# A change to a kernel

A Trainium2 kernel in raw Bass. Each change is traced through the code before it is run; then its result is given, and at the end why.

## The inputs

From the reference program:

~~~python
D_MODEL = 1024
BATCH = 1
SEQ = 256
DEPTH = 2
DEC_BATCH = 8
DEC_SEQ = 16
PAST_LEN = 128
CHUNK = 64
Q_BLOCK = 128
EPS = 1e-6
N_MOD = 6
POOL_GROUPS = 4
POOL_GDIM = 64
POOL_WIDTH = POOL_GROUPS * POOL_GDIM
POOL_WINDOWS = (2, 4, 8, 16)
POOL_HIST = max(POOL_WINDOWS) - 1
GMLP_GROUPS = 4
GMLP_GDIM = 64
GMLP_WIDTH = GMLP_GROUPS * GMLP_GDIM
GMLP_CHUNK = 128
ATT_HEADS = 4
ATT_QK_DIM = 64
ATT_V_DIM = 128
ATT_QK_WIDTH = ATT_HEADS * 2 * ATT_QK_DIM
ATT_WIDTH = ATT_HEADS * ATT_V_DIM
MIX_WIDTH = POOL_WIDTH + GMLP_WIDTH + ATT_WIDTH
IN_WIDTH = POOL_WIDTH + 2 * GMLP_WIDTH + 2 * ATT_QK_WIDTH + ATT_WIDTH
SPLIT_POINTS = (POOL_WIDTH, POOL_WIDTH + GMLP_WIDTH, POOL_WIDTH + 2 * GMLP_WIDTH,
                POOL_WIDTH + 2 * GMLP_WIDTH + ATT_QK_WIDTH,
                POOL_WIDTH + 2 * GMLP_WIDTH + 2 * ATT_QK_WIDTH)
REL_BUCKETS = 32
REL_MAX_DIST = 128
PEER_HEADS = 8
PEER_NKEYS = 128
PEER_EXPERTS = PEER_NKEYS * PEER_NKEYS
PEER_HALF = 128
PEER_TOPK = 16
def setup_inputs(seed: int = 0) -> dict:
    key = jax.random.key(seed)
    ks = jax.random.split(key, 32)
    f32 = jnp.float32
    D = D_MODEL
    def nrm(k, shape, s):
        return jax.random.normal(k, shape, f32) * s
    return {
        'x_prompt': nrm(ks[0], (BATCH, SEQ, D), 1.0),
        'x_sample': nrm(ks[1], (DEC_BATCH, DEC_SEQ, D), 1.0),
        'c_prompt': nrm(ks[2], (BATCH, D), 1.0),
        'c_sample': nrm(ks[3], (DEC_BATCH, D), 1.0),
        'cache_k': nrm(ks[4], (DEPTH, DEC_BATCH, PAST_LEN, ATT_HEADS, 2 * ATT_QK_DIM), 1.0),
        'cache_v': nrm(ks[5], (DEPTH, DEC_BATCH, PAST_LEN, ATT_HEADS, ATT_V_DIM), 1.0),
        'state_pool': nrm(ks[6], (DEPTH, DEC_BATCH, POOL_HIST, POOL_WIDTH), 1.0),
        'rel_bias': nrm(ks[7], (REL_BUCKETS, ATT_HEADS), 0.2),
        'w_ada': nrm(ks[8], (DEPTH, D, N_MOD * D), 0.5 * D ** -0.5),
        'b_ada': nrm(ks[9], (DEPTH, N_MOD * D), 0.02),
        'g_norm': 1.0 + nrm(ks[10], (DEPTH, 2, D), 0.05),
        'w_in': nrm(ks[11], (DEPTH, D, IN_WIDTH), D ** -0.5),
        'w_out': nrm(ks[12], (DEPTH, MIX_WIDTH, D), MIX_WIDTH ** -0.5),
        'w_pool': nrm(ks[13], (DEPTH, POOL_GROUPS, POOL_GDIM, POOL_GDIM), POOL_GDIM ** -0.5),
        's_pool': 1.0 + nrm(ks[14], (DEPTH, POOL_WIDTH), 0.1),
        'g_gv': 1.0 + nrm(ks[15], (DEPTH, GMLP_WIDTH), 0.05),
        'w_s': nrm(ks[16], (DEPTH, GMLP_GROUPS, GMLP_CHUNK, GMLP_CHUNK), GMLP_CHUNK ** -0.5),
        'b_s': 1.0 + nrm(ks[17], (DEPTH, GMLP_GROUPS, GMLP_CHUNK), 0.1),
        'g_qk': 1.0 + nrm(ks[18], (DEPTH, 2, ATT_QK_DIM), 0.05),
        'lam_vecs': nrm(ks[19], (DEPTH, 4, ATT_QK_DIM), 0.1),
        'g_sub': 1.0 + nrm(ks[20], (DEPTH, ATT_WIDTH), 0.05),
        'w_pq': nrm(ks[21], (DEPTH, D, PEER_HEADS * PEER_QDIM), D ** -0.5),
        'sub_keys': nrm(ks[22], (DEPTH, PEER_HEADS, 2, PEER_NKEYS, PEER_HALF), PEER_HALF ** -0.5),
        'u_tab': nrm(ks[23], (DEPTH, PEER_EXPERTS, D), D ** -0.5),
        'v_tab': nrm(ks[24], (DEPTH, PEER_EXPERTS, D), PEER_HEADS ** -0.5),
    }
def setup_inputs(seed=0):
    import zlib
    import numpy as np
    out = dict(_drawn_inputs(seed))
    spreads = {}
    factors = {'s_pool': 2.756, 'lam_vecs': 5.106, 'g_sub': 4.292, 'b_s': 3.014}
    for name, (base, spread) in spreads.items():
        noise = np.random.default_rng([zlib.crc32(name.encode()), seed]).standard_normal(out[name].shape)
        drawn = base * np.exp(spread * noise) if base else spread * noise
        out[name] = __import__('jax').numpy.asarray(drawn.astype(out[name].dtype))
    for name, factor in factors.items():
        out[name] = (out[name] * factor).astype(out[name].dtype)
    return out
~~~

## The kernel

This version passes the check below. Parts that the changes do not touch are left out, as marked.

~~~python
import math
from contextlib import ExitStack
import numpy as np
import concourse.bass as bass
from concourse import mybir
F32 = mybir.dt.float32
BF16 = mybir.dt.bfloat16
U32 = mybir.dt.uint32
ALU = mybir.AluOpType
ACT = mybir.ActivationFunctionType
AX = mybir.AxisListType
DEPTH, D, P = 2, 1024, 128
SEQ, NB, NS, PAST = 256, 8, 16, 128
# ... lines 14 to 17 left out
SEG = HIST + NS
NMOD = 6
C9 = 1 + NB
H = 4
CHUNK = 64
PH, TOPK, NKEY = 8, 16, 128
NEG = -1e30
BUCKETS = 32
DIST = 512
UNITS = 2 * DEPTH
WIDE = (P, SEQ)
NT = tuple(WIDE[n % 2] // P for n in range(UNITS))
T0 = tuple(sum(NT[:n]) for n in range(UNITS + 1))
TILES = T0[UNITS]
PARTS_OF = (2,) + (1,) * (TILES - 1)
EP0 = tuple(sum(PARTS_OF[:t]) for t in range(TILES + 1))
LINE = (NB * SEG, HIST + SEQ)
C_ID, C_ONE, C_BLK, C_MP, C_MS, C_IOTA, C_SEL, C_CNT = 0, 128, 256, 384, 512, 640, 768, 804
C_EPS = C_CNT + 2 * SEQ + 2
C_N = C_EPS + 1
# ... lines 38 to 49 left out
WSLOT = KD * P + NKEY
NWR = 4
MAPS = H * P + 2 * 64
ROUNDS = (((0, 4, 3, 5), (4, 8, 7, 9)), ((0, 2, 1, 3), (2, 4, 3, 5), (4, 6, 5, 7), (6, 8, 7, 9)))
R0 = tuple(sum(len(ROUNDS[m % 2]) for m in range(n)) for n in range(UNITS + 1))
TURNS = (2, 1, 2)
TR0 = tuple(sum(TURNS[m % 3] for m in range(t)) for t in range(TILES + 1))
LBANK = (5, 6, 4)
TBANK = ((4, 6), (4,), (6, 4))
PVBANK = (5, 5, 6)
OUTS = tuple(4 * n for n in range(UNITS + 1))
NR = 18
QUAD = 32
NFULL = 4 * 16
NCAND = NFULL + 12 * 4
NBATCH = P // 4
LAG = 16
HEAD = 104
def rows(kind, t, a, b):
# ... lines 69 to 105 stand in the diff
ADA_N = ADA_G * KD
ADA_W = 4 * 512
ADA_SP = 6
ADA_BUF = 7
ADA_LATE = (38, 39)
# ... lines 111 to 118 left out
ADA_TURN = [sum(ADA_SLOT[y] == ADA_SLOT[x] for y in range(ADA_SP, x + 1)) for x in range(ADA_N)]
FLIP_AT = {11 + f: (f,) for f in range(6)}
def build(nc, a, o):
    ctx = ExitStack()
    with ctx:
        here = [(nc.sbuf_base + 63) // 64 * 64]
        def at(name, shape, off, dt=F32):
            return nc.alloc_sbuf_tensor_at(name, [P] + shape, dt, offset=off)
# ... lines 127 to 129 left out
        def own(name, shape, dt=F32):
            return at(name, shape, room(int(np.prod(shape)) * (2 if dt == BF16 else 4)), dt)
        cst = own("cst", [C_N])
        par = [own(f"par{l}", [Q_N]) for l in range(DEPTH)]
        xg = [own(f"x{g}", [KD, WIDE[g]]) for g in range(2)]
        hg = [own(f"h{g}", [KD, WIDE[g]]) for g in range(2)]
        mods = [own(f"mods{l}", [NMOD * KD, C9]) for l in range(DEPTH)]
        keys = (2 * P, P, 2 * P)
        bias = [own(f"bias{k}", [H, keys[k]]) for k in range(3)]
        zaE = [own(f"zaE{g}", [2, LINE[g]]) for g in range(2)]
        lam = own("lam", [4 + 128])
        st = own("st", [160])
        resid = own("resid", [P])
        iob = own("iob", [TOPK], BF16)
        eU = [own(f"eU{s}", [P], U32) for s in range(3)]
        eV = [own(f"eV{s}", [P], U32) for s in range(3)]
        adot = [own(f"adot{s}", [P]) for s in range(3)]
        gate = [own(f"gate{s}", [P]) for s in range(3)]
        eF = own("eF", [P])
        cT = own("cT", [KD, 32])
# ... lines 150 to 155 stand in the diff
        X1, X2 = W + 16384, W + 24576
        qkT = [at(f"qkT{g}", [2 * H, WIDE[g]], W) for g in range(2)]
        vtok = [at(f"vtok{g}", [g + 1, 512], W + 8192) for g in range(2)]
        zv = [at(f"zv{g}", [g + 1, 256], W + (10240, 12288)[g]) for g in range(2)]
        zuT = [at(f"zuT{g}", [2, WIDE[g]], W + (11264, 14336)[g]) for g in range(2)]
# ... lines 161 to 193 left out
        half = [PH // 2, TOPK]
# ... lines 195 to 209 left out
        ysb = [hg[g][:].rearrange("p k n -> p (k n)")[:, 0:D] for g in range(2)]
        assert here[0] <= nc.sbuf_usable_end, (here[0], nc.sbuf_usable_end)
        ps = ctx.enter_context(nc.psum_tensor("ps", [P, 8, 512], F32))
        line_d = nc.dram_tensor("bias_line", (H, DIST), F32, kind="Internal").ap()
        def sem(name):
            return ctx.enter_context(nc.semaphore(name))
        def sems(name, n):
            return [sem(f"{name}{s}") for s in range(n)]
        ld_first, ld_const, ld_x, ld_hist, ld_bias, st_line, st_out = (sem(n) for n in ("ld_first", "ld_const", "ld_x", "ld_hist", "ld_bias", "st_line", "st_out"))
        ld_ada, ld_adp, ld_w, ld_r = sems("ld_ada", ADA_SP), sems("ld_adp", ADA_BUF), sems("ld_w", NWR), sems("ld_r", NR)
        silu_done, adm_pe, adm_ev, ada_tr, mods_done = (sem(n) for n in ("silu_done", "adm_pe", "adm_ev", "ada_tr", "mods_done"))
        flip_pe, flip_ev, line_pe, line_ev, bias_init, bias_done = (
            sem(n) for n in ("flip_pe", "flip_ev", "line_pe", "line_ev", "bias_init", "bias_done"))
        dve_chain = sem("dve_chain")
        sq_done, ss_pe, ms_done, rt_done, h_done, x_done = (
            sem(n) for n in ("sq_done", "ss_pe", "ms_done", "rt_done", "h_done", "x_done"))
        z_pe, z_ev = sem("z_pe"), sem("z_ev")
        qksq, qkss, qkms, qkrt, qk_done = (sem(n) for n in ("qksq", "qkss", "qkms", "qkrt", "qk_done"))
        pool_d, pool_pe, pool_ev = sem("pool_d"), sem("pool_pe"), sem("pool_ev")
        ws_done, vms_done, vrt_done, vn_done, gm_pe, gm_done = (
            sem(n) for n in ("ws_done", "vms_done", "vrt_done", "vn_done", "gm_pe", "gm_done"))
        lamdot, lamexp, qpad_done, apad_zero = sem("lamdot"), sem("lamexp"), sem("qpad_done"), sem("apad_zero")
        hist_zero, hist_in, hist_out, xn_done = (sem(n) for n in ("hist_zero", "hist_in", "hist_out", "xn_done"))
        lg_pe, mk_done, mx_done, exp_done, a_done, tr_pe, tr_ev, pv_pe = (
            sem(n) for n in ("lg_pe", "mk_done", "mx_done", "exp_done", "a_done", "tr_pe", "tr_ev", "pv_pe"))
        past_pe, past_ev, vln_done = sem("past_pe"), sem("past_ev"), sem("vln_done")
        osq, oss, oms, ort, o_done, wo_pe = (sem(n) for n in ("osq", "oss", "oms", "ort", "o_done", "wo_pe"))
        q2_pe, q2_ev, sc_pe, sc_ev = sem("q2_pe"), sem("q2_ev"), sem("sc_pe"), sem("sc_ev")
        tvs_done, texp_done, eu_done, ef_pe, ev_done, sel_done = (
# ... lines 239 to 245 stand in the diff
            def step(ins, s):
                ins.then_inc(s, 1)
                count[s.name] = count.get(s.name, 0) + 1
                eng.wait_ge(s, count[s.name])
            return step
        hist_s = [zaE[0][:, c, :].rearrange("p (b s) -> p b s", b=NB) for c in range(2)]
        def streams(x):
            return x.rearrange("p (b s) -> p b s", b=NB)
        def chunk(n, kind, i):
            return wring[W_AT[n, kind, i] % NWR]
# ... lines 256 to 261 stand in the diff
            elif kind == "maps":
                eng.wait_ge(gm_pe, n + 1)
            elif kind == "ck":
                eng.wait_ge(lg_pe, 4 * T0[n + 1])
            elif kind == "cv":
                eng.wait_ge(past_pe, n // 2 + 1)
            elif kind == "out":
                eng.wait_ge(wo_pe, KD * n + i + 1)
            else:
                eng.wait_ge(sc_pe, 2 * PH * n + i + 1)
        @block.sync
        def _(sp):
            sp.dma_start(cT[:], a["cT"]).then_inc(ld_first, 16)
            sp.dma_start(cst[:], a["cst"]).then_inc(ld_first, 16)
# ... lines 276 to 289 left out
            def load_w(n, kind, i):
# ... lines 291 to 294 left out
                src = {"z": "win", "maps": "maps", "ck": "ckT", "cv": "cv", "out": "wout", "pq": "wpq"}[kind]
                src = a[src][n // 2, n % 2] if kind == "maps" else a[src][n // 2, i]
                sp.dma_start(dst[:, 0:src.shape[-1]], src).then_inc(ld_w[w % NWR], 16)
# ... lines 298 to 311 left out
            for n in range(UNITS):
# ... lines 313 to 318 left out
                if n == 1:
                    sp.wait_ge(o_done, T0[2])
                    sp.dma_start(hin[:], a["spT"][1]).then_inc(ld_hist, 16)
            for g in range(2):
                sp.wait_ge(y_add, T0[UNITS - 1 + g])
# ... lines 324 to 326 left out
        def _(g):
            g.memset(brev[0][:, :, P:2 * P], NEG).then_inc(bias_init, 1)
            def toeplitz(k, q0, nq, k0, nk, first):
                src = bass.AP(line_d.tensor, DIST // 2 + first - (nq - 1), [[1, nq], [DIST, H], [1, nk]])
                g.dma_start(brev[k][q0:q0 + nq, :, k0:k0 + nk], src).then_inc(ld_bias, 16)
# ... lines 332 to 343 left out
                    g.wait_ge(adm_pe, ADA_PREV[x] + 1)
                g.dma_start(wada[ADA_SLOT[x]][:], a["wada"][x // KD, x % KD]).then_inc(ld_adp[ADA_SLOT[x]], 16)
            g.wait_ge(flip_pe, 6)
            g.wait_ge(adm_pe, ADA_N)
            for p, (kind, n) in enumerate(ORDER):
# ... lines 349 to 369 stand in the diff
            def copy(dst, src, **k):
                return act.activation(dst, src, ACT.Copy, **k)
            def rsqrt(dst, src, size, taken):
                step(act.activation(dst, src, ACT.Ln, bias=cst[:, C_EPS:C_EPS + 1], scale=1.0 / size), taken)
                return act.activation(dst, dst, ACT.Exp, scale=-0.5)
# ... lines 375 to 378 left out
            step(copy(line[0:H, :], ps[0:H, 7, :]), line_ev)
            act.dma_start(line_d, line[0:H, :]).then_inc(st_line, 16)
            def ada_copy(x):
# ... lines 382 to 384 left out
                act.wait_ge(adm_pe, x + 1)
                if m >= 2:
                    act.wait_ge(ada_tr, m - 1)
                copy(mpart[m % 2][:], ps[:, 2 + m % 2, :]).then_inc(adm_ev, 1)
            ada_copy(KD - 1)
# ... lines 390 to 395 stand in the diff
                        gelu(GELU_AT[p])
                    if p in WT_AT:
                        diagonals(WT_AT[p])
                at_[0] = max(at_[0], to)
            def tick(n, k):
                gathers(tick_at(n, k))
                if n == 0:
                    for x in ADA_AT.get(k, ()):
# ... lines 404 to 407 left out
            def clear():
                act.wait_ge(hist_zero, 1)
                act.wait_ge(sel_done, 1)
                copy(Wd[:].rearrange("p q m -> p (q m)"), zaE[1][:, 0, 0:1].broadcast_to([P, P * QUAD])).then_inc(wd_zero, 1)
            def gelu(t):
                act.wait_ge(u_dot, (t + 1) * P)
# ... lines 414 to 433 stand in the diff
                if n and w == 0:
                    act.wait_ge(h_done, 4 * n)
                rsqrt(rs[:, 0:WIDE[g]], ps[:, 6, 0:WIDE[g]], D, ms_done).then_inc(rt_done, 1)
                if g:
                    m = mods[l]
                    for k in range(KD):
                        act.wait_ge(xn_done, 4 * l + 2 * w + k // 4 + 1)
                        ins = act.activation(hg[1][:, k, :], hg[1][:, k, :], ACT.Identity, bias=m[:, 3 * w * KD + k, 0:1], scale=m[:, (3 * w + 1) * KD + k, 0:1])
                        if k % 4 == 3:
                            ins.then_inc(h_done, 1)
            def front(n):
                g, l = n % 2, n // 2
                N, x, h = WIDE[g], xg[g], hg[g]
                tiles = range(T0[n], T0[n + 1])
                if n != 1:
                    tick(n, T_NORM)
                if n > 1:
                    act.wait_ge(sel_done, T0[n])
                if l:
                    act.wait_ge(y_add, T0[n - 1])
# ... lines 454 to 509 left out
                for c in range(2):
                    scale = par[l][:, Q_SP + c:Q_SP + c + 1]
                    src = ps[:, 6, c * SEQ:c * SEQ + SEQ]
                    if g == 0:
                        src = ps[:, 6, c * SEQ:c * SEQ + NB * SEG].rearrange("p (b s) -> p b s", b=NB)[:, :, 0:NS]
# ... lines 515 to 528 left out
                for i, t in enumerate(tiles):
                    tick(n, T_TURN + i)
                    k = t % 3
                    if k == 0:
                        act.wait_ge(apad_zero, l + 1)
                        for b in range(2):
                            act.wait_ge(tr_pe, TR0[t] + b + 1)
                            hs = slice(2 * b, 2 * b + 2)
                            src = ps[:, TBANK[0][b], :].rearrange("p (h k q) -> p h k q", h=2, k=2)
# ... lines 538 to 540 left out
                            copy(aT[:, hs, 1, :], src[:, :, 1, :]).then_inc(tr_ev, 1)
                        act.wait_ge(past_pe, l + 1)
                        copy(o_past[:], ps[:, 4, :]).then_inc(past_ev, 1)
                    elif k == 1:
                        act.wait_ge(tr_pe, TR0[t] + 1)
                        copy(aT[:, :, 0, :], ps[:, 4, :].rearrange("p (h q) -> p h q", h=H)).then_inc(tr_ev, 1)
                    else:
                        for b in range(2):
# ... lines 549 to 551 left out
                            copy(aT[:, 2 * b:2 * b + 2].rearrange("p h k q -> p (h k q)"), ps[:, TBANK[2][b], :]).then_inc(tr_ev, 1)
# ... lines 553 to 569 left out
                def scores_out(u):
                    act.wait_ge(sc_pe, 2 * PH * n + u + 1)
                    for i in range(NT[n]):
                        ins = copy(picking(n)[0][i][:, u, :], ps[:, 6, i * P:(i + 1) * P])
                    ins.then_inc(sc_ev, 1)
                for u in range(2 * PH):
# ... lines 576 to 579 left out
                    copy(q2[u % 2][n == 0][:, 0:N], ps[:, 4 + u % 2, 0:N]).then_inc(q2_ev, 1)
# ... lines 581 to 586 left out
                    if n == 0 and u in ADA_PQ:
                        ada_copy(ADA_PQ[u])
                scores_out(2 * PH - 1)
                if n:
                    for i, t in enumerate(tiles):
# ... lines 592 to 605 stand in the diff
            front(2)
            gathers(RES_OF[2] + 1)
            front(3)
            gathers(END + 1)
        @block.vector
        def _(dve):
            step = counted(dve)
            chain = dve_chain
            tt, ts, stt, red = nc.vector.tensor_tensor, nc.vector.tensor_scalar, nc.vector.scalar_tensor_tensor, nc.vector.tensor_reduce
            recip = nc.vector.reciprocal
            dve.wait_ge(ld_first, 16 * 4)
            step(nc.vector.tensor_copy(iob[:], cst[:, C_IOTA:C_IOTA + TOPK]), chain)
            step(nc.vector.memset(zaE[1][:, :, 0:HIST], 0.0), hist_zero)
            def modulation(m):
# ... lines 620 to 622 left out
                src = ps[:, 7, 0:4 * 4 * C9].rearrange("p (c q e) -> p q c e", c=4, q=4)
                for i in range(2):
# ... lines 625 to 628 left out
                    ins = tt(dst, src[:, 2 * i:2 * i + 2], bada, ALU.add)
                    if j % 3 == 1:
                        step(ins, chain)
                        gn = par[l][:, Q_GN + j // 3 * KD:Q_GN + (j // 3 + 1) * KD].unsqueeze(2).broadcast_to([P, KD, C9])
                        ins = stt(mods[l][:, rows_, :], mods[l][:, rows_, :], 1.0, gn, ALU.add, ALU.mult)
                    step(ins, mods_done)
            modulation(0)
            def bias_part(f):
                k, half = f // 2, f % 2
                dve.wait_ge(flip_pe, f + 1)
                step(nc.vector.tensor_copy(bias[k][:, 2 * half:2 * half + 2, :].rearrange("p h k -> p (h k)"), ps[:, 7, 0:2 * keys[k]]), flip_ev)
                if f == 5:
                    nc.vector.memset(bias[1][0:CHUNK, :, CHUNK:P], NEG)
                    step(nc.vector.memset(bias[2][0:CHUNK, :, P + CHUNK:2 * P], NEG), bias_done)
            at_ = [0]
            def gathers(to):
# ... lines 645 to 654 stand in the diff
                if n == 0:
                    if k in SPREAD_AT:
                        modulation(SPREAD_AT[k])
                    for f in FLIP_AT.get(k, ()):
                        bias_part(f)
            def dot(p):
                n = ORDER[p][1]
# ... lines 662 to 672 stand in the diff
                m = mods[t // 3]
                row = 5 * KD
                x = xg[int(t % 3 > 0)]
# ... lines 676 to 682 stand in the diff
                y = ysb[0].rearrange("p (k b s) -> p k b s", k=KD, b=NB)
                src = ps[:, 2:4, :].rearrange("p v (k b s) -> p (v k) b s", k=4, b=NB)
                step(tt(y, src, m[:, row:row + KD, 1:C9].unsqueeze(3).broadcast_to([P, KD, NB, NS]), ALU.mult), chain)
                step(tt(x[:].rearrange("p k n -> p (k n)"), x[:].rearrange("p k n -> p (k n)"), ysb[0], ALU.add), y_add)
            def spread(m, g, row, k0, k1):
                if g:
                    return m[:, row + k0:row + k1, 0:1].broadcast_to([P, k1 - k0, SEQ])
                return m[:, row + k0:row + k1, 1:C9].unsqueeze(3).broadcast_to([P, k1 - k0, NB, NS])
            def prompt_norm(n, w):
# ... lines 692 to 695 left out
                for k in (0, 4):
                    tt(hg[1][:, k:k + 4, :], xg[1][:, k:k + 4, :], r.unsqueeze(1).broadcast_to([P, 4, SEQ]), ALU.mult).then_inc(xn_done, 1)
            def front(n):
                g, l = n % 2, n // 2
                N, x, h = WIDE[g], xg[g], hg[g]
                tiles = range(T0[n], T0[n + 1])
# ... lines 702 to 793 left out
                def gmlp():
                    dve.wait_ge(gm_pe, n + 1)
                    reps, wide = ((NB, NS), (2, P))[g]
                    for c in range(2):
                        bs = pl[:, Q_BS + c * P:Q_BS + c * P + wide].unsqueeze(1).broadcast_to([P, reps, wide])
                        src = ps[:, 4, c * N:(c + 1) * N].rearrange("p (n i) -> p n i", n=reps)
# ... lines 800 to 802 left out
                for i, t in enumerate(tiles):
# ... lines 804 to 810 left out
                    for e in range(4):
                        dve.wait_ge(lg_pe, 4 * t + e + 1)
                        src = ps[:, LBANK[(4 * i + e) % 3], 0:2 * keys[k]].rearrange("p (h k) -> p h k", h=2)
# ... lines 814 to 833 left out
                row = 2 * KD
                for c in range(KD):
                    tick(n, T_OUT + c)
                    dve.wait_ge(wo_pe, KD * n + c + 1)
                    src = ps[:, 4 + c % 2, 0:N]
# ... lines 839 to 888 left out
            def experts(n, i, t, part):
                l = n // 2
                size = PH // PARTS_OF[t]
                hs = slice(part * size, (part + 1) * size)
                js = slice(part * 2 * size, (part + 1) * 2 * size)
                ks = slice(part * size * TOPK, (part + 1) * size * TOPK)
# ... lines 895 to 928 left out
                step(tt(tv[:, hs], tv[:, hs], top.unsqueeze(2).broadcast_to([P, size, TOPK]), ALU.subtract), tvs_done)
                lo = slice(0, size)
                ts(ta[:, lo], ti[:, hs], 4, None, ALU.logical_shift_right)
                ts(tb[:, lo], ti[:, hs], 2, None, ALU.logical_shift_right)
                step(nc.vector.tensor_copy(tif[:, lo], ti[:, hs]), chain)
                ts(taf[:, lo], ta[:, lo], 1.0, None, ALU.mult)
                step(ts(tbf[:, lo], tb[:, lo], 1.0, -12.0, ALU.mult, ALU.add), chain)
                ts(below[:, lo], tif[:, lo], float(NFULL), None, ALU.is_ge)
                step(tt(taf[:, lo], taf[:, lo], tbf[:, lo], ALU.max), chain)
                step(stt(tif[:, lo], taf[:, lo], -16.0, tif[:, lo], ALU.mult, ALU.add), chain)
                step(ts(tbf[:, lo], taf[:, lo], 12.0, -48.0, ALU.mult, ALU.add), chain)
                step(tt(tbf[:, lo], tbf[:, lo], below[:, lo], ALU.mult), chain)
                step(tt(tbf[:, lo], tbf[:, lo], tif[:, lo], ALU.add), chain)
                sh = sif[:, js].rearrange("p (h j) k -> p h j k", j=2)
                io = iob[:].unsqueeze(1).broadcast_to([P, wide, TOPK])
                e4 = eq[:, 0:size]
                e3 = e4.rearrange("p h a b -> p (h a) b")
                for j, pos in enumerate((taf, tbf)):
                    if j:
                        between(7)
# ... lines 949 to 958 stand in the diff
                step(red(top, tv[:, hs], AX.X, ALU.add), chain)
                step(recip(top, top), chain)
                ins = tt(gate[t % 3][:, ks].rearrange("p (h k) -> p h k", h=size), tv[:, hs], top.unsqueeze(2).broadcast_to([P, size, TOPK]), ALU.mult)
                step(ins, sel_done if part + 1 == PARTS_OF[t] else chain)
            front(0)
            front(1)
            gathers(RES_OF[0] + 1)
            front(2)
            gathers(RES_OF[2] + 1)
            front(3)
            gathers(END + 1)
        @block.tensor
        def _(pe):
            mm = nc.tensor.matmul
            idn = cst[:, C_ID:C_ID + P]
            ones = cst[:, C_ONE:C_ONE + P]
            blk = cst[:, C_BLK:C_BLK + P]
            sel = cst[:, C_SEL:C_SEL + 4 * C9]
            pe.wait_ge(ld_first, 16 * 4)
            mm(ps[0:H, 7, :], relb[0:BUCKETS, :], oneh[0:BUCKETS, :], start=True, stop=True).then_inc(line_pe, 1)
# ... lines 979 to 991 left out
            def spread(m):
# ... lines 993 to 998 left out
                for c in range(4):
                    ins = mm(ps[:, 7, c * 4 * C9:(c + 1) * 4 * C9], mpart[m % 2][:, c * P:(c + 1) * P], sel, start=True, stop=True)
# ... lines 1001 to 1004 left out
            def turn_bias(f):
                k, half = f // 2, f % 2
# ... lines 1007 to 1009 left out
                if f:
                    pe.wait_ge(flip_ev, f)
                src = brev[k][:, 2 * half:2 * half + 2, :].rearrange("p h k -> p (h k)")
                mm(ps[:, 7, 0:2 * keys[k]], flip[:, int(k == 0), :], src, start=True, stop=True).then_inc(flip_pe, 1)
            at_ = [0]
# ... lines 1015 to 1025 stand in the diff
                at_[0] = max(at_[0], to)
            def tick(n, k):
                gathers(tick_at(n, k))
                if n == 0:
                    if k in SPREAD_AT:
                        spread(SPREAD_AT[k])
                    for x in ADA_AT.get(k, ()):
                        product(x)
                    for f in FLIP_AT.get(k, ()):
                        turn_bias(f)
            def tokens(t):
                if t:
                    pe.wait_ge(u_dot, t * P)
                g = int(t % 3 > 0)
                cols = slice((t % 3 - 1) * P * g, (t % 3 - 1) * P * g + P)
                for k in range(KD):
                    ins = nc.tensor.transpose(ps[:, k // 4, k % 4 * P:(k % 4 + 1) * P], hg[g][:, k, cols], idn)
                ins.then_inc(htok_pe, 1)
            def turn_indices(t):
                pe.wait_ge(eu_done, EP0[t + 1])
                if t == 0:
                    pe.wait_ge(mods_done, DEPTH * NMOD)
                if turned[0]:
                    pe.wait_ge(ev_done, turned[0])
                if turned[1]:
                    pe.wait_ge(wd_done, turned[1])
# ... lines 1052 to 1081 stand in the diff
                N, h = WIDE[g], hg[g]
                tiles = range(T0[n], T0[n + 1])
                def square_sum(k):
                    ins = mm(ps[:, 6, 0:N], ones, sq[g][:, k, :], start=(k == 0), stop=(k == KD - 1))
                    if k == KD - 1:
                        ins.then_inc(ss_pe, 1)
                def weight(kind, i, k):
                    return chunk(n, kind, i)[:, k * P:(k + 1) * P]
# ... lines 1090 to 1096 left out
                for u in range(ZN):
                    tick(n, T_Z + u)
                    if n == 1 and u == 5:
                        turn_indices(0)
# ... lines 1101 to 1143 left out
                def logits(i, t):
                    k = t % 3
                    for e in range(4):
# ... lines 1147 to 1154 left out
                        else:
                            pe.wait_ge(mk_done, 4 * T0[n] + f - 2)
                        j, pair = e // 2, e % 2
# ... lines 1158 to 1180 left out
                def turn(i, t):
                    k = t % 3
                    pe.wait_ge(a_done, t + 1)
                    pe.wait_ge(mk_done, 4 * T0[n + 1])
# ... lines 1185 to 1220 left out
                for i, t in enumerate(tiles):
# ... lines 1222 to 1225 left out
                    mm(ps[:, 4, :], ones, o_sq[t % 3][:], start=True, stop=True).then_inc(oss, 1)
                for c in range(KD):
                    tick(n, T_OUT + c)
                    if c == 0:
                        pe.wait_ge(oms, T0[n + 1])
# ... lines 1231 to 1233 left out
                    for k in range(KD):
                        if c == 0 and k == 4:
                            pe.wait_ge(o_done, T0[n + 1])
# ... lines 1237 to 1253 left out
                for u in range(2 * PH):
# ... lines 1255 to 1258 left out
                    for k in range(KD):
                        if u == 0:
                            pe.wait_ge(h_done, 4 * n + 2 + k // 4 + 1)
                        ins = mm(ps[:, 4 + u % 2, 0:N], weight("pq", u, k), h[:, k, :], start=(k == 0), stop=(k == KD - 1))
# ... lines 1263 to 1267 left out
                    if n == 0 and u == 3:
                        tokens(0)
                scores(2 * PH - 1)
                if n == 0:
                    spread(ADA_G - 1)
                if n:
# ... lines 1274 to 1280 stand in the diff
            front(2)
            gathers(RES_OF[2] + 1)
            front(3)
            gathers(END + 1)
def buckets():
    r = np.arange(-DIST // 2, DIST // 2)
    n = np.abs(r)
    large = np.minimum(15, 8 + np.floor(2 * np.log2(np.maximum(n, 8) / 8) + 1e-9).astype(int))
    bucket = np.where(r > 0, 16, 0) + np.where(n < 8, n, large)
    return (bucket[None, :] == np.arange(BUCKETS)[:, None]).astype(np.float32)
def constants():
    c = np.zeros((P, C_N), np.float32)
    i = np.arange(P)
    c[:, C_ID:C_ID + P] = np.eye(P)
# ... lines 1295 to 1299 left out
    q = np.arange(4 * C9)
# ... lines 1301 to 1311 left out
    return np.stack([f128, f16], axis=1).astype(np.float32)
def kernel(x_prompt, x_sample, c_prompt, c_sample, cache_k, cache_v, state_pool, rel_bias, w_ada, b_ada,
# ... lines 1314 to 1317 left out
    A = np.asarray
    con = np.ascontiguousarray
# ... lines 1320 to 1323 left out
    small = [
# ... lines 1325 to 1327 left out
        np.tile(A(g_qk).transpose(0, 2, 1), (1, 2, 1)),
        A(g_sub).reshape(DEPTH, H, P).transpose(0, 2, 1),
        np.repeat(A(b_s).reshape(DEPTH, 2, 2, P), 64, axis=2).transpose(0, 2, 1, 3).reshape(DEPTH, P, 2 * P),
# ... lines 1331 to 1333 left out
    ws = A(w_s).transpose(0, 3, 1, 2)
    wss = np.tile(A(w_s)[:, :, :NS, :NS].transpose(0, 3, 1, 2), (1, NB, 1, NB))
    wpool = A(w_pool).reshape(DEPTH, 2, P, 64).transpose(0, 2, 1, 3).reshape(DEPTH, P, 128)
    maps = np.stack([np.concatenate([v.reshape(DEPTH, P, H * P), wpool], axis=2) for v in (wss, ws)], axis=1)
    sk = A(sub_keys).reshape(DEPTH, 2 * PH, NKEY, P).transpose(0, 1, 3, 2)
    given = {
        "x0": con(A(x_sample).reshape(NB * NS, KD, P).transpose(2, 1, 0)),
        "x1": con(A(x_prompt).reshape(SEQ, KD, P).transpose(2, 1, 0)),
        "cT": con(np.pad(c, ((0, 32 - C9), (0, 0))).reshape(32, KD, P).transpose(2, 1, 0)),
        "cst": constants(),
        "flip": flips(),
        "oneh": buckets(),
        "rel_bias": A(rel_bias),
        "par": con(np.concatenate(small, axis=2)),
        "wada": con(A(w_ada).reshape(DEPTH, KD, P, ADA_G // DEPTH, ADA_W).transpose(0, 3, 1, 2, 4).reshape(ADA_G, KD, P, ADA_W)),
        "win": con(columns(w_in, ZG)),
        "maps": con(maps),
        "wout": con(columns(w_out, [P * n for n in range(KD)])),
        "wpq": con(np.concatenate([columns(w_pq, [P * n for n in range(2 * PH)]), sk], axis=3)),
# ... lines 1353 to 1360 stand in the diff
        wanted |= {f"y{g}": (P, KD, WIDE[g]), f"v{g}": (DEPTH, P, g + 1, H * P), f"k{g}": (DEPTH, P, H, WIDE[g])}
    nc = bacc.Bacc("TRN2", target_bir_lowering=False, num_devices=1)
    ins = {n: nc.dram_tensor(f"in_{n}", v.shape, F32, kind="ExternalInput").ap() for n, v in given.items()}
    outs = {n: nc.dram_tensor(f"out_{n}", s, F32, kind="ExternalOutput").ap() for n, s in wanted.items()}
    build(nc, ins, outs)
    got = run_bass_kernel_spmd(nc, [{f"in_{n}": v for n, v in given.items()}], core_ids=[0]).results[0]
    r = {n: np.asarray(got[f"out_{n}"]) for n in wanted}
    y = [r[f"y{g}"].transpose(2, 1, 0).reshape(WIDE[g], D) for g in range(2)]
    v = [r[f"v{g}"].transpose(0, 2, 1, 3).reshape(DEPTH, WIDE[g], H, P) for g in range(2)]
    k = [r[f"k{g}"].transpose(0, 3, 2, 1) for g in range(2)]
    ps_ = r["pool0"].reshape(DEPTH, P, 2, NB, HIST).transpose(0, 3, 4, 2, 1).reshape(DEPTH, NB, HIST, 256)
    pp = r["pool1"].transpose(0, 3, 1, 2).reshape(DEPTH, 1, HIST, 256)
    return (con(y[1].reshape(1, SEQ, D)), con(y[0].reshape(NB, NS, D)),
            con(k[1].reshape(DEPTH, 1, SEQ, H, P)), con(v[1].reshape(DEPTH, 1, SEQ, H, P)),
            con(pp), con(k[0].reshape(DEPTH, NB, NS, H, P)),
            con(v[0].reshape(DEPTH, NB, NS, H, P)), con(ps_),
            con(r["gv"].reshape(DEPTH, NB, NS, 256)))
~~~

## The check

Each version is built for the chip and then run in the instruction-level simulator with its race detector on. The run must end, and the outputs must be finite and agree with the reference within bounds. A version can fail by a data race, a semaphore race, a deadlock, NaN or inf, wrong values, a read of memory that it has not written, or a refusal by the build. The simulator fills memory that was never written with NaN and refuses most reads of bytes that still belong to an earlier tile.

## Change 1, to the kernel above

~~~diff
--- before.py
+++ after.py
@@ -69,37 +69,52 @@
     return [(kind, t * P + i) for i in range(a, b)]
 def mixed(x, y):
     return [e for pair in zip(x, y) for e in pair]
+FUSED = (4, 5)
+TURNED = tuple(t for t in range(TILES) if t not in FUSED)
+TI = {t: i for i, t in enumerate(TURNED)}
+FI = {t: i for i, t in enumerate(FUSED)}
+NDG = 3
 ORDER = []
 for _l in range(DEPTH):
     _t = 3 * _l
-    _h = (HEAD, P)[_l]
-    ORDER += rows("u", _t, (P - HEAD) * _l, P) + rows("v", _t, 0, _h) + mixed(rows("v", _t, _h, P), rows("u", _t + 1, 0, P - _h))
-    ORDER += rows("u", _t + 1, P - _h, P) + rows("u", _t + 2, 0, LAG) + mixed(rows("u", _t + 2, LAG, P), rows("v", _t + 1, 0, P - LAG))
+    if _l:
+        ORDER += rows("u", _t, P - HEAD, P) + rows("v", _t, 0, P) + rows("f", _t + 1, 0, P) + rows("f", _t + 2, 0, P)
+        continue
+    ORDER += rows("u", _t, 0, P) + rows("v", _t, 0, HEAD) + mixed(rows("v", _t, HEAD, P), rows("u", _t + 1, 0, P - HEAD))
+    ORDER += rows("u", _t + 1, P - HEAD, P) + rows("u", _t + 2, 0, LAG) + mixed(rows("u", _t + 2, LAG, P), rows("v", _t + 1, 0, P - LAG))
     ORDER += rows("v", _t + 1, P - LAG, P)
-    if _l + 1 < DEPTH:
-        ORDER += rows("v", _t + 2, 0, HEAD) + mixed(rows("v", _t + 2, HEAD, P), rows("u", _t + 3, 0, P - HEAD))
-    else:
-        ORDER += rows("v", _t + 2, 0, P)
+    ORDER += rows("v", _t + 2, 0, HEAD) + mixed(rows("v", _t + 2, HEAD, P), rows("u", _t + 3, 0, P - HEAD))
 END = len(ORDER)
 AT = {e: p for p, e in enumerate(ORDER)}
-TOK_AT = {AT["u", t * P]: t for t in range(TILES)}
-GELU_AT = {AT["u", t * P + P - 1] + 1: t for t in range(TILES)}
-WT_AT = {AT["v", t * P]: t for t in range(TILES)}
-OUT_AT = {AT["v", t * P + P - 1] + 1: t for t in range(TILES)}
+FIRST_OF = {t: AT["f" if t in FUSED else "u", t * P] for t in range(TILES)}
+TOK_AT = {p: t for t, p in FIRST_OF.items()}
+GELU_AT = {AT["u", t * P + P - 1] + 1: t for t in TURNED}
+WT_AT = {AT["v", t * P]: t for t in TURNED}
+OUT_AT = {AT["f" if t in FUSED else "v", t * P + P - 1] + 1: t for t in range(TILES)}
 RES_AT = {p + (3 if t < TILES - 1 else 0): t for p, t in OUT_AT.items()}
 RES_OF = {t: p for p, t in RES_AT.items()}
+Y_BANK = (2, 2, 2, 2, 4, 2)
+YT_BANK = (2, 2, 2, 2, 6, 6)
+SIZE = [2 if kind == "f" else 1 for kind, n in ORDER]
+BASE = [sum(SIZE[:p]) for p in range(END)]
+SLOT = [b % NR for b in BASE]
+assert all(size == 1 or b % 2 == 0 for size, b in zip(SIZE, BASE))
+LOADS = [sum(SLOT[q] == SLOT[p] for q in range(p + 1)) for p in range(END)]
+def holders(p):
+    held = [next((q for q in range(p - 1, -1, -1) if (slot - SLOT[q]) % NR < SIZE[q]), None) for slot in range(SLOT[p], SLOT[p] + SIZE[p])]
+    return sorted({q for q in held if q is not None})
 LOG_EXP = "natural_log_exp_and_others"
 T_NORM, T_Z, T_MAPS, T_LG, T_TURN, T_ONORM, T_OUT, T_NORM2, T_PQ, T_EXP = 0, 1, 19, 20, 22, 24, 26, 34, 35, 51
 COST = [8] + [4] * ZN + [5] + [8, 8, 10, 10, 20, 6] + [4] * KD + [8] + [5] * (2 * PH) + [6] * 16
 FIRST = [0] + [7] * ZN + [6] + [9, 9, 12, 12, 24, 8] + [8] * KD + [20] + [11] * (2 * PH) + [6] * 8
 LEAD = 24
-SPAN = ((0, 0), (0, AT["u", T0[1] * P] - LEAD), (AT["u", 2 * P] + 1, AT["v", 2 * P] + HEAD - 16), (RES_OF[2] + 1, AT["u", T0[3] * P] - LEAD))
+SPAN = ((0, 0), (0, FIRST_OF[T0[1]] - LEAD), (AT["u", 2 * P] + 1, AT["v", 2 * P] + HEAD - 16), (RES_OF[2] + 1, FIRST_OF[T0[3]] - LEAD))
 def tick_at(n, k):
     a, b = SPAN[n]
     last = T_EXP + 8
     if k >= last:
         t = T0[n] + 1
-        return b + LEAD + (AT["u", t * P] - LEAD - b - LEAD) * (k + 1 - last) // 8
+        return b + LEAD + (FIRST_OF[t] - LEAD - b - LEAD) * (k + 1 - last) // 8
     cost = FIRST if n == 1 else COST[:last]
     return a + (b - a) * sum(cost[:k + 1]) // sum(cost)
 ADA_G = DEPTH * NMOD // 2
@@ -150,6 +165,8 @@
         wring = [own(f"wring{s}", [WSLOT]) for s in range(NWR)]
         G0 = room(NR * D * 4)
         ring = [at(f"ring{s}", [D], G0 + s * D * 4) for s in range(NR)]
+        pair = [at(f"pair{s}", [2 * D], G0 + s * 2 * D * 4) for s in range(NR // 2)]
+        dg = [own(f"dg{s}", [P]) for s in range(NDG)]
         WD = room(P * QUAD * 4)
         Wd = at("Wd", [P, QUAD], WD)
         W = room(38912)
@@ -239,7 +256,9 @@
             sem(n) for n in ("tvs_done", "texp_done", "eu_done", "ef_pe", "ev_done", "sel_done"))
         htok_pe, u_dot, gelu_done, w_done, w_pe, wd_zero, wd_done = (
             sem(n) for n in ("htok_pe", "u_dot", "gelu_done", "w_done", "w_pe", "wd_zero", "wd_done"))
+        f_gelu, f_diag, f_pe = sem("f_gelu"), sem("f_diag"), sem("f_pe")
         v_pe, y_ev, y_pe, y_add = sem("v_pe"), sem("y_ev"), sem("y_pe"), sem("y_add")
+        one_row = a["uv"].rearrange("e (j d) -> (e j) d", j=2)
         block = ctx.enter_context(nc.Block())
         def counted(eng):
             count = {}
@@ -256,6 +275,12 @@
         def loaded(eng, n, kind, i):
             w = W_AT[n, kind, i]
             eng.wait_ge(ld_w[w % NWR], 16 * (w // NWR + 1))
+        def row_loaded(eng, p):
+            eng.wait_ge(ld_r[SLOT[p]], 16 * LOADS[p])
+        def weighed(eng, t, c):
+            eng.wait_ge(v_pe, TI[t] * NBATCH + c + 1)
+        def summed(eng, m):
+            eng.wait_ge(f_pe, FI[m // P] * P + m % P + 1)
         def used(eng, n, kind, i):
             if kind == "z":
                 eng.wait_ge(z_pe, ZN * n + i + 1)
@@ -349,21 +374,27 @@
                 t, i = n // P, n % P
                 if p == 15:
                     g.wait_ge(mods_done, DEPTH * NMOD)
-                if p >= NR:
-                    before, m = ORDER[p - NR]
+                for q in holders(p):
+                    before, m = ORDER[q]
                     if before == "u":
                         g.wait_ge(u_dot, m + 1)
+                    elif before == "v":
+                        weighed(g, m // P, m % P // 4)
                     else:
-                        g.wait_ge(v_pe, m // 4 + 1)
-                if kind == "u":
+                        summed(g, m)
+                if kind == "f":
+                    if i == 0:
+                        g.wait_ge(eu_done, EP0[t] + 1)
+                    g.indirect_dma_start(pair[SLOT[p] // 2][:], None, a["uv"], bass.IndirectOffsetOnAxis(ap=eU[t % 3][:, i:i + 1], axis=0)).then_inc(ld_r[SLOT[p]], 16)
+                elif kind == "u":
                     if i * PARTS_OF[t] % P == 0:
                         g.wait_ge(eu_done, EP0[t] + i * PARTS_OF[t] // P + 1)
-                    g.indirect_dma_start(ring[p % NR][:], None, a["u"], bass.IndirectOffsetOnAxis(ap=eU[t % 3][:, i:i + 1], axis=0)).then_inc(ld_r[p % NR], 16)
+                    g.indirect_dma_start(ring[SLOT[p]][:], None, one_row, bass.IndirectOffsetOnAxis(ap=eU[t % 3][:, i:i + 1], axis=0)).then_inc(ld_r[SLOT[p]], 16)
                 else:
                     if i == 0:
-                        g.wait_ge(ev_done, t + 1)
+                        g.wait_ge(ev_done, TI[t] + 1)
                     tok = QUAD * (i % 4) + i // 4
-                    g.indirect_dma_start(ring[p % NR][:], None, a["v"], bass.IndirectOffsetOnAxis(ap=eV[t % 3][:, tok:tok + 1], axis=0)).then_inc(ld_r[p % NR], 16)
+                    g.indirect_dma_start(ring[SLOT[p]][:], None, one_row, bass.IndirectOffsetOnAxis(ap=eV[t % 3][:, tok:tok + 1], axis=0)).then_inc(ld_r[SLOT[p]], 16)
         @block.scalar
         def _(act):
             step = counted(act)
@@ -390,6 +421,8 @@
             at_ = [0]
             def gathers(to):
                 for p in range(at_[0], to):
+                    if p < END and ORDER[p][0] == "f":
+                        gelu_one(ORDER[p][1])
                     if p in OUT_AT:
                         outputs(OUT_AT[p])
                     if p in GELU_AT:
@@ -414,20 +447,27 @@
                 act.activation(adot[t % 3][:], adot[t % 3][:], ACT.Gelu).then_inc(gelu_done, 1)
                 if t < T0[UNITS - 1]:
                     act.preload_act_table_set(LOG_EXP)
+            def gelu_one(m):
+                act.wait_ge(u_dot, m + 1)
+                one = adot[m // P % 3][:, m % P:m % P + 1]
+                act.activation(one, one, ACT.Gelu).then_inc(f_gelu, 1)
             def diagonals(t):
-                act.wait_ge(w_pe, t + 1)
+                act.wait_ge(w_pe, TI[t] + 1)
                 act.wait_ge(wd_zero, 1)
-                if t:
-                    act.wait_ge(v_pe, NBATCH * t)
+                if TI[t]:
+                    act.wait_ge(v_pe, NBATCH * TI[t])
                 dst = Wd[:].rearrange("p (q c) m -> p q (c m)", q=4)[:, :, 0:QUAD * QUAD:QUAD + 1]
                 copy(dst, ps[:, 7, 0:P].rearrange("p (q c) -> p q c", q=4)).then_inc(wd_done, 1)
             def outputs(t):
-                act.wait_ge(v_pe, NBATCH * (t + 1))
+                if t in FUSED:
+                    summed(act, t * P + P - 1)
+                else:
+                    weighed(act, t, NBATCH - 1)
                 if t:
                     act.wait_ge(y_add, t)
                 if t % 3 == 1:
                     act.wait_ge(htok_pe, t + 2)
-                copy(ysb[int(t % 3 > 0)], ps[:, 2:4, :].rearrange("p b d -> p (b d)")).then_inc(y_ev, 1)
+                copy(ysb[int(t % 3 > 0)], ps[:, Y_BANK[t]:Y_BANK[t] + 2, :].rearrange("p b d -> p (b d)")).then_inc(y_ev, 1)
             def root(n, w):
                 act.wait_ge(ss_pe, 2 * n + w + 1)
                 g, l = n % 2, n // 2
@@ -592,14 +632,15 @@
                         for k in range(8):
                             tick(n, T_EXP + 8 * i + k)
                         softmax(n, t, 0)
-                        indices(t)
+                        if t in TI:
+                            indices(t)
             def softmax(n, t, part):
                 act.wait_ge(tvs_done, EP0[t] + part + 1)
                 v = tvs[n == 0][:, part * PH // PARTS_OF[t]:(part + 1) * PH // PARTS_OF[t], :]
                 act.activation(v, v, ACT.Exp).then_inc(texp_done, 1)
             def indices(t):
-                act.wait_ge(ef_pe, t + 1)
-                copy(eV[t % 3][:], ps[:, 7, 0:P]).then_inc(ev_done, 1)
+                act.wait_ge(ef_pe, TI[t] + 1)
+                copy(eV[t % 3][:], ps[:, 7, 0:P], bias=1.0).then_inc(ev_done, 1)
             front(0)
             front(1)
             gathers(RES_OF[0] + 1)
@@ -645,10 +686,12 @@
                 for p in range(at_[0], to):
                     if p in WT_AT:
                         weights(WT_AT[p])
+                    if p < END and ORDER[p][0] in "uf":
+                        dot(p)
+                    if p and ORDER[p - 1][0] == "f":
+                        diagonal(ORDER[p - 1][1])
                     if p in RES_AT:
                         y_residual(RES_AT[p])
-                    if p < END and ORDER[p][0] == "u":
-                        dot(p)
                 at_[0] = max(at_[0], to)
             def tick(n, k):
                 gathers(tick_at(n, k))
@@ -662,11 +705,19 @@
                 t, k = n // P, n % P
                 if k == 0:
                     dve.wait_ge(htok_pe, t + 1)
-                dve.wait_ge(ld_r[p % NR], 16 * (p // NR + 1))
-                nc.vector.tensor_tensor_reduce(ring[p % NR][:], ring[p % NR][:], ps[:, 0:2, :].rearrange("p b d -> p (b d)"), 1.0, 0.0,
+                row_loaded(dve, p)
+                row = ring[SLOT[p]][:]
+                nc.vector.tensor_tensor_reduce(row, row, ps[:, 0:2, :].rearrange("p b d -> p (b d)"), 1.0, 0.0,
                                                ALU.mult, ALU.add, adot[t % 3][:, k:k + 1]).then_inc(u_dot, 1)
+            def diagonal(m):
+                t, i = m // P, m % P
+                f = FI[t] * P + i
+                dve.wait_ge(f_gelu, f + 1)
+                if f >= NDG:
+                    dve.wait_ge(f_pe, f - NDG + 1)
+                ts(dg[f % NDG][:], cst[:, C_ID:C_ID + P], adot[t % 3][:, i:i + 1], gate[t % 3][:, i:i + 1], ALU.mult, ALU.mult).then_inc(f_diag, 1)
             def weights(t):
-                dve.wait_ge(gelu_done, t + 1)
+                dve.wait_ge(gelu_done, TI[t] + 1)
                 tt(adot[t % 3][:], adot[t % 3][:], gate[t % 3][:], ALU.mult).then_inc(w_done, 1)
             def y_residual(t):
                 dve.wait_ge(y_pe, t + 1)
@@ -676,7 +727,7 @@
                 if t % 3:
                     cols = slice((t % 3 - 1) * P, (t % 3) * P)
                     for k in range(KD):
-                        src = ps[:, 2 + k // 4, k % 4 * P:(k % 4 + 1) * P]
+                        src = ps[:, YT_BANK[t] + k // 4, k % 4 * P:(k % 4 + 1) * P]
                         ins = stt(x[:, k, cols], src, m[:, row + k, 0:1], x[:, k, cols], ALU.mult, ALU.add)
                     step(ins, y_add)
                     return
@@ -949,10 +1000,13 @@
                     step(tt(e3, pos[:, lo].rearrange("p h k -> p (h k)").unsqueeze(2).broadcast_to([P, wide, TOPK]), io, ALU.is_equal), chain)
                     step(tt(e4, e4, sh[:, :, j, :].unsqueeze(2).broadcast_to([P, size, TOPK, TOPK]), ALU.mult), chain)
                     step(red(pick[j][:, 0:wide], e3, AX.X, ALU.add), chain)
-                if t:
-                    dve.wait_ge(ef_pe, t)
+                before = sum(s < t for s in TURNED)
+                if before:
+                    dve.wait_ge(ef_pe, before)
                 step(stt(eF[:, ks], pick[0][:, 0:wide], float(NKEY), pick[1][:, 0:wide], ALU.mult, ALU.add), chain)
-                if l:
+                if t in TI:
+                    step(ts(eF[:, ks], eF[:, ks], 2.0, float(2 * l * NKEY * NKEY), ALU.mult, ALU.add), chain)
+                elif l:
                     step(ts(eF[:, ks], eF[:, ks], float(l * NKEY * NKEY), None, ALU.add), chain)
                 step(nc.vector.tensor_copy(eU[t % 3][:, ks], eF[:, ks]), eu_done)
                 dve.wait_ge(texp_done, EP0[t] + part + 1)
@@ -1015,11 +1069,15 @@
             turned = [0, 0]
             def gathers(to):
                 for p in range(at_[0], to):
+                    if TOK_AT.get(p, 0) in FUSED:
+                        tokens(TOK_AT[p])
+                    if p and ORDER[p - 1][0] == "f":
+                        weigh_one(p - 1)
                     if p in OUT_AT:
                         turn_outputs(OUT_AT[p])
                     if p in WT_AT:
                         turn_weights(WT_AT[p])
-                    if TOK_AT.get(p, 0):
+                    if TOK_AT.get(p, 0) and TOK_AT[p] not in FUSED:
                         tokens(TOK_AT[p])
                     if p < END and ORDER[p][0] == "v" and ORDER[p][1] % 4 == 3:
                         batch(ORDER[p][1] // 4)
@@ -1052,30 +1110,42 @@
                 nc.tensor.transpose(ps[:, 7, 0:P], eF[:], idn).then_inc(ef_pe, 1)
                 turned[0] += 1
             def turn_weights(t):
-                pe.wait_ge(w_done, t + 1)
+                pe.wait_ge(w_done, TI[t] + 1)
                 pe.wait_ge(ev_done, turned[0])
                 if turned[1]:
                     pe.wait_ge(wd_done, turned[1])
                 nc.tensor.transpose(ps[:, 7, 0:P], adot[t % 3][:], idn).then_inc(w_pe, 1)
                 turned[1] += 1
+            def weigh_one(p):
+                m = ORDER[p][1]
+                t, i = m // P, m % P
+                f = FI[t] * P + i
+                if i == 0:
+                    if Y_BANK[t] == 2:
+                        pe.wait_ge(y_add, t - FI[t])
+                row_loaded(pe, p)
+                pe.wait_ge(f_diag, f + 1)
+                for half in range(2):
+                    ins = mm(ps[:, Y_BANK[t] + half, :], dg[f % NDG][:], pair[SLOT[p] // 2][:, D + half * 512:D + (half + 1) * 512], start=(i == 0), stop=(i == P - 1))
+                ins.then_inc(f_pe, 1)
             def batch(b):
                 t, c = b // NBATCH, b % NBATCH
                 if c == 0:
-                    pe.wait_ge(wd_done, t + 1)
+                    pe.wait_ge(wd_done, TI[t] + 1)
                     if t:
                         pe.wait_ge(y_add, t)
                 at4 = [AT["v", 4 * b + q] for q in range(4)]
                 for p in at4:
-                    pe.wait_ge(ld_r[p % NR], 16 * (p // NR + 1))
+                    row_loaded(pe, p)
                 for half in range(2):
                     for q in range(4):
-                        ins = mm(ps[QUAD * q:QUAD * q + QUAD, 2 + half, :], Wd[:, QUAD * q + c, :], ring[at4[q] % NR][:, half * 512:(half + 1) * 512],
+                        ins = mm(ps[QUAD * q:QUAD * q + QUAD, 2 + half, :], Wd[:, QUAD * q + c, :], ring[SLOT[at4[q]]][:, half * 512:(half + 1) * 512],
                                  start=(c == 0), stop=(c == NBATCH - 1), tile_position=(0, QUAD * q))
                 ins.then_inc(v_pe, 1)
             def turn_outputs(t):
                 pe.wait_ge(y_ev, t + 1)
                 for k in range(KD):
-                    ins = nc.tensor.transpose(ps[:, 2 + k // 4, k % 4 * P:(k % 4 + 1) * P], ysb[int(t % 3 > 0)][:, k * P:(k + 1) * P], idn)
+                    ins = nc.tensor.transpose(ps[:, YT_BANK[t] + k // 4, k % 4 * P:(k % 4 + 1) * P], ysb[int(t % 3 > 0)][:, k * P:(k + 1) * P], idn)
                 ins.then_inc(y_pe, 1)
             def front(n):
                 g, l = n % 2, n // 2
@@ -1274,7 +1344,8 @@
                     for i, t in enumerate(tiles):
                         for k in range(8):
                             tick(n, T_EXP + 8 * i + k)
-                        turn_indices(t)
+                        if t in TI:
+                            turn_indices(t)
             front(0)
             front(1)
             gathers(RES_OF[0] + 1)
@@ -1353,8 +1424,7 @@
         "spT": con(A(state_pool).reshape(DEPTH, NB, HIST, 2, P).transpose(0, 4, 3, 1, 2).reshape(DEPTH, P, 2 * NB * HIST)),
         "ckT": con(A(cache_k).transpose(0, 3, 4, 1, 2).reshape(DEPTH, H, P, NB * PAST)),
         "cv": con(A(cache_v).transpose(0, 3, 2, 1, 4).reshape(DEPTH, H, PAST, NB * P)),
-        "u": con(A(u_tab).reshape(DEPTH * NKEY * NKEY, D)),
-        "v": con(A(v_tab).reshape(DEPTH * NKEY * NKEY, D)),
+        "uv": np.concatenate([A(u_tab).reshape(DEPTH * NKEY * NKEY, D), A(v_tab).reshape(DEPTH * NKEY * NKEY, D)], axis=1),
     }
     wanted = {"gv": (DEPTH, NB * NS, 256), "pool0": (DEPTH, P, 2 * NB * HIST), "pool1": (DEPTH, 2, P, HIST)}
     for g in range(2):
~~~

### Trace

1. The diff in order.
- ORDER: tiles 4 and 5 become kind "f" with one gather per row; `TI`, `FI`, `SLOT`, `LOADS`, `holders`, `Y_BANK` and `YT_BANK` are new.
- SBUF: `pair` aliases `ring`; `dg` adds three [P] fp32 buffers.
- Semaphores: `f_gelu`, `f_diag`, `f_pe`. The DRAM view `one_row` is new.
- gpsimd: waits through `holders`; gathers from `a["uv"]` or `one_row`.
- ACT: `gelu_one`; `outputs` picks its banks; `indices` is skipped for fused tiles and has bias 1.0.
- DVE: `dot` also runs for "f"; `diagonal` is new; `y_residual` moves after `dot`; eF is doubled for turned tiles.
- PE: `weigh_one`; tokens are hoisted for fused tiles; `turn_indices` is skipped for them.
- Host: u and v are concatenated.

2. Slots. Tiles 0 to 3 give 4*256 = 1024 single entries. The first f has base 1024 and slot 1024 % 18 = 16, so it takes `pair[8]` (slots 16, 17). The next takes `pair[0]`, and bases stay even. `pair[s]` starts at G0 + s*2*D*4, which is `ring[2s]`. Its first half is the u row and its second half, from D, is `ring[2s+1]`. NR//2 = 9 pairs fill 18 slots exactly.

3. Are load counts and reuse right? `LOADS[p]` counts loads starting in the same slot, and each posts 16 to `ld_r[SLOT[p]]`. A pair posts only to its even slot, and `row_loaded` reads that one. For the first f, `holders` finds the two v entries in slots 16 and 17, and both are waited through `weighed`. For the tenth f, the holder is the first f, waited with `f_pe` >= 1. That weigh follows `f_diag`, `f_gelu` and `u_dot`, so the in-place dot is finished too. One load is in flight per semaphore. Closed.

4. Indices. Row e of uv is [u, v], so `one_row` row 2e is u and 2e+1 is v. For a layer-1 turned tile, eF = 2x + 2*16384 = 2(x+16384). eV is the transpose plus 1.0, at most 65535, exact in fp32. A fused tile uses x+16384 into 32768 rows of 2D. The extra `ts` on eF is stepped on `chain` on both sides. The ScalarE Copy with an immediate bias is a scale-and-add activation; no operand rule is broken.

5. Are the ev/ef/w counters still consistent? Turned tiles are 0..3, so `TI[t]` = t there, and `ef_pe`, `ev_done`, `w_pe`, `wd_done` and `v_pe` end at 4, 4, 4, 4 and 128. For t = 4 and 5, `before` = 4, which `ef_pe` reaches at tile 3. Fused gathers wait for `eu_done` >= `EP0[4]`+1 = 6 and 7, the increments of those tiles. Closed.

6. Fused steady state, row f = 5 of tile 4. DVE dot makes `u_dot` 518. ACT `gelu_one(m=517)` waits 518 and makes `f_gelu` 6. One position later DVE `diagonal` waits `f_gelu` 6 and `f_pe` >= 3, so `dg[2]` has been read for f = 2. PE waits `f_diag` 6 and makes `f_pe` 6. `dot(p)` precedes `diagonal(p-1)`; it needs only the load, whose holder is already weighed. No cycle. The two pointer scalars, `adot` and `gate`, are both fp32. ACT changes one column of `adot` while DVE writes another.

7. Is `gate` ready? In unit 3, `tick_at` gives F4 + 13j for j = 1..8 during tile 5's experts, up to F4+104, where F4 is the first row of tile 4. `gate[1]` was written and stepped with `sel_done` at the end of `experts` for tile 4. Tile 5's diagonals come only in `gathers(END + 1)`, after `gate[2]` is written. ACT runs those same ticks before `softmax(5)`; the DVE waits `texp_done` only after its last `between(7)`, so its dots up to that point have been issued. No cycle there.

8. Can tile 4's start deadlock? At F4 PE runs `tokens(4)` (`u_dot` >= 512), then `turn_outputs(3)`. ACT at F4 first runs `gelu_one`, needing `u_dot` 513, which needs `htok_pe` 5 from that `tokens(4)`, ahead of `turn_outputs` on PE. Then `outputs(3)` gives `y_ev` 4, PE gives `y_pe` 4, and DVE takes it at F4+3. DVE's diagonals for f = 0, 1, 2 need no `f_pe`. This explains the hoist; it closes.

9. Tile 5's start, F5. PE `tokens(5)` waits `u_dot` 640, reached by the dot of F5-1. DVE `dot(F5)` waits `htok_pe` 6; ACT `gelu_one` waits 641, then `outputs(4)` waits `f_pe` 128, `y_add` 4, `htok_pe` 6. PE reaches `f_pe` 128 right after `tokens(5)`, with `f_diag` 128 from DVE at F5. `turn_outputs(4)` follows. DVE's residual at F5+3 needs `f_pe` >= 128 for f = 130, which is present. Closed.

10. PSUM banks. Tile 4 accumulates in banks 4 and 5, last used by the q2 products. PE's `scores(15)` precedes these ticks and uses the q2 copy; its own wait is in a left-out line. Tile 5 accumulates in banks 2 and 3 after `y_add` >= 5-1 = 4, so tile 3's residual has read them. Each half is 512 fp32, one bank, with `start` once per bank. `outputs(4)` reads 4:6 while DVE reads 0 and 1.

11. Transposes of tiles 4 and 5 go to banks 6 and 7. The last score copy, the eV copy and the diagonals copy on ACT precede `outputs(4)` in ACT's FIFO, and PE waits `y_ev` 5. Tile 5's transposes wait `y_ev` 6, whose copy waits `y_add` 5, so tile 4's residual has read 6 and 7. The same wait protects `ysb[1]`. `htok_pe` 6 protects `hg[1]` from tile 4's copy.

12. Does moving `y_residual` after `dot` block earlier tiles? At RES of tile 0, `dot` needs tile 1's tokens, already issued, and a load whose holder is 18 back. At tile 1 the entry is a v, so no dot runs, and `batch` for tile 2 waits `y_add` 2, from a residual that needs only `y_pe` 2. Tile 2 is as tile 0. At END the dot is guarded, and the last diagonal precedes `y_residual(5)`, which needs it. Closed.

13. Arithmetic. A fused gather puts token p's i-th expert on partition p. `dg` is diag(gelu(adot)*gate), so the matmul adds weight times v row to row p over i = 0..127. The result is token-major, like the old banks 2:4, and is transposed the same way.

14. Space. `dg` adds 1536 bytes per partition. `Q_N`, the width of `par`, is in a left-out line, so the total cannot be formed. Three semaphores are added. Gelu and Exp alternate once near `softmax(5)`; the Trainium skill says a back-end pass puts the load before an activation that needs it.

15. Weighing. No fault follows from the printed lines. The riskiest new access is tile 5's accumulation over banks 2 and 3, closed by `pe.wait_ge(y_add, t - FI[t])`; next is tile 4's use of banks 4 and 5, closed by PE order behind the last scores. The remaining risk is space and left-out waits. The forecast is a pass.

Verdict before the run: it passes the check (chance of passing: 83 in 100).

### Result

The version read memory that it had not written, or went out of bounds.

~~~text
RuntimeError: Attempt to read data for sbuf tensor ring16_101 (id: 58) accessed memory that's potentially conflicting with
  - pair8_111 (line 141, 
~~~

## Trying a fix

The message, cut after `pair8_111 (line 141,`, refuses a read through `ring16`; 141 belongs to `pair8`, the conflicting tensor. Tiles 0 to 3 fill bases 0 to 1023, so the first fused row has slot 1024 % 18 = 16. Its gather writes `pair[8]`, which takes over the bytes of `ring16` and `ring17`. Next, `dot` reads those bytes through `row = ring[SLOT[p]][:]`, a different tensor whose data has been replaced. Change 1 set this off by calling `dot` for "f" while keeping the ring handle. Addresses and waits agree; ownership does not. A repair can read and overwrite a fused row through the pair that the gather wrote. `weigh_one` already uses it. A single tensor over all slots could disturb likely early aliases, so only the handle in `dot` changes.

~~~diff
--- before.py
+++ after.py
@@ -707,5 +707,5 @@
                     dve.wait_ge(htok_pe, t + 1)
                 row_loaded(dve, p)
-                row = ring[SLOT[p]][:]
+                row = pair[SLOT[p] // 2][:, 0:D] if ORDER[p][0] == "f" else ring[SLOT[p]][:]
                 nc.vector.tensor_tensor_reduce(row, row, ps[:, 0:2, :].rearrange("p b d -> p (b d)"), 1.0, 0.0,
                                                ALU.mult, ALU.add, adot[t % 3][:, k:k + 1]).then_inc(u_dot, 1)
~~~

The fused gather, the in-place dot and the weighing matmuls now all name the same pair tensor, so the second half remains owned by it too. Single rows keep their ring handles, and no ring read follows a fused write to its slot. Waits, counts and space stay unchanged; the build evidently got past allocation. A later fault in the fused phase, such as a PSUM race or a wait in left-out lines, could still have been hidden. A pass is likely. Chance of passing: 84 in 100.

The patched version passed the check.

The run confirms that the renamed handle removes the refusal and that nothing hidden behind it fails; the patched version was not run on a chip. The patch only quiets the check: addresses, data and waits are as before. It gives up no overlap and no part of the change. Another place is the `ring` and `pair` lines, as slices of one tensor; the try's objection, likely early aliases, guessed at left-out lines.

## Why change 1 failed

The check refuses most reads of bytes that still belong to an earlier tile. It goes by the tensor through which the bytes were last written, not by address alone. In the kernel before the change, the gather, `dot` and `batch` all named `ring[p % NR]`, so writer and reader always agreed.

`row_loaded` orders the fused dot behind its gather, so no wait was missing. By the code's addresses and the full semaphore wait, a chip would read the right row with either handle.

The trace in hindsight. Step 3 closed too early, and the conclusion of step 15 did not hold. Step 2 rightly showed that `pair[s]` starts at `ring[2s]`, but step 3 closed on "One load is in flight per semaphore". Equal addresses plus a semaphore were taken to make the read good, and the tensor name under which the bytes had been written was not asked for. The printed lines showed one odd reader: the fused gather and `weigh_one` use `pair[SLOT[p] // 2]`, while `dot` kept `ring[SLOT[p]][:]`.

Step 15 said "No fault follows from the printed lines" and ranked the PSUM accumulation as the riskiest access. It left this aliased read out, so its forecast of a pass fell with it. The deciding numbers that hold are slot 16 in step 2 and the load count and reuse order in step 3: what was missing was ownership, not order.

To carry over. When a change lays a second tensor over an existing buffer, list for each read the handle of the last writer as well as the address. In this checker most reads through the other handle are refused even when address and semaphore order are right.
